# A change to a kernel

A Trainium2 kernel in raw Bass. Each change is traced through the code before it is run; then its result is given, and at the end why.

## The inputs

From the reference program:

~~~python
D_MODEL = 1024
BATCH = 1
SEQ = 256
DEPTH = 1
HEAD_DIM = 64
MOBA_HEADS = 8
NSA_HEADS = 8
NSA_KV_HEADS = 2
NSA_GROUP = NSA_HEADS // NSA_KV_HEADS
MIX_WIDTH = (MOBA_HEADS + NSA_HEADS) * HEAD_DIM
MOBA_BLOCK = 256
MOBA_TOPK = 3
NSA_CMP_LEN = 32
NSA_CMP_STRIDE = 16
NSA_SLC_BLOCK = 64
NSA_SLC_TOPN = 16
NSA_WINDOW = 512
NSA_BRANCHES = 3
N_EXPERTS = 32
TOP_K = 4
D_FF = D_MODEL
SWIGLU_LIMIT = 7.0
SWIGLU_ALPHA = 1.702
MOE_ROW_BLOCK = 256
Q_BLOCK = 64
RMS_EPS = 1e-5
NEG_BIG = -1e30
NSA_GATE_COLS = NSA_BRANCHES * NSA_HEADS
IN_COLS = 3 * MOBA_HEADS * HEAD_DIM + NSA_HEADS * HEAD_DIM + 2 * NSA_BRANCHES * NSA_KV_HEADS * HEAD_DIM + NSA_GATE_COLS
kernel_name = 'hybrid_moba_nsa_moe_alibi'
_drawn_inputs = setup_inputs
def setup_inputs(seed: int = 0) -> dict:
    key = jax.random.key(seed)
    k = jax.random.split(key, 20)
    hd, L = HEAD_DIM, NSA_CMP_LEN
    def nrm(kk, shape, scale):
        return jax.random.normal(kk, shape, jnp.float32) * scale
    return {
        'x': nrm(k[0], (BATCH, SEQ, D_MODEL), 1.0),
        'attn_norm_g': 1.0 + nrm(k[1], (DEPTH, D_MODEL), 0.02),
        'w_in': nrm(k[2], (DEPTH, D_MODEL, IN_COLS), D_MODEL ** -0.5),
        'cmp_pe_k': nrm(k[3], (DEPTH, L, hd), 0.1),
        'cmp_pe_v': nrm(k[4], (DEPTH, L, hd), 0.1),
        'cmp_w1_k': nrm(k[5], (DEPTH, L * hd, hd), (L * hd) ** -0.5),
        'cmp_w2_k': nrm(k[6], (DEPTH, hd, hd), hd ** -0.5),
        'cmp_w1_v': nrm(k[7], (DEPTH, L * hd, hd), (L * hd) ** -0.5),
        'cmp_w2_v': nrm(k[8], (DEPTH, hd, hd), hd ** -0.5),
        'w_out': nrm(k[9], (DEPTH, MIX_WIDTH, D_MODEL), MIX_WIDTH ** -0.5),
        'ffn_norm_g': 1.0 + nrm(k[10], (DEPTH, D_MODEL), 0.02),
        'w_router': nrm(k[11], (DEPTH, D_MODEL, N_EXPERTS), D_MODEL ** -0.5),
        'b_router': nrm(k[12], (DEPTH, N_EXPERTS), 0.01),
        'w_up': nrm(k[13], (DEPTH, N_EXPERTS, D_MODEL, 2 * D_FF), D_MODEL ** -0.5),
        'b_up': nrm(k[14], (DEPTH, N_EXPERTS, 2 * D_FF), 0.01),
        'w_down': nrm(k[15], (DEPTH, N_EXPERTS, D_FF, D_MODEL), D_FF ** -0.5),
        'b_down': nrm(k[16], (DEPTH, N_EXPERTS, D_MODEL), 0.01),
        'final_norm_g': 1.0 + nrm(k[17], (D_MODEL,), 0.02),
    }
def setup_inputs(seed=0):
    import zlib
    import numpy as np
    out = dict(_drawn_inputs(seed))
    spreads = {}
    factors = {'cmp_pe_k': 3.153, 'b_up': 8.0, 'b_down': 8.0, 'final_norm_g': 2.872}
    for name, (base, spread) in spreads.items():
        noise = np.random.default_rng([zlib.crc32(name.encode()), seed]).standard_normal(out[name].shape)
        drawn = base * np.exp(spread * noise) if base else spread * noise
        out[name] = __import__('jax').numpy.asarray(drawn.astype(out[name].dtype))
    for name, factor in factors.items():
        out[name] = (out[name] * factor).astype(out[name].dtype)
    return out
~~~

## The kernel

This version passes the check below. Parts that the changes do not touch are left out, as marked.

~~~python
from contextlib import ExitStack
import concourse.bass as bass
from concourse import mybir
P = 128
ALU = mybir.AluOpType
ACT = mybir.ActivationFunctionType
AX = mybir.AxisListType
F32 = mybir.dt.float32
I32 = mybir.dt.int32
U32 = mybir.dt.uint32
ds = bass.ds
TOK = 64
# ... lines 13 to 17 left out
def hybrid_layer(nc, x, attn_norm_g, w_in, cmp_pe_k, cmp_pe_v, cmp_w1_k, cmp_w2_k, cmp_w1_v, cmp_w2_v, w_out,
                 ffn_norm_g, w_router, b_router, w_up, b_up, w_down, b_down, final_norm_g, out):
    _, S, D = x.shape
    E = w_router.shape[2]
    F = w_down.shape[2]
    HD = 64
    H = 8
    G = 2
    HG = H // G
    NT = S // P
    KD = D // P
# ... lines 29 to 40 left out
    UNITS = 10
    PAIRS = UNITS // 2
# ... lines 43 to 49 left out
    UP_UNITS = 4
    DOWN_UNITS = 2
    EXPERT_UNITS = UP_UNITS + DOWN_UNITS
    HALVED = 2
    HALF_END = UNITS + EXPERT_UNITS * HALVED
    EXTRAS = (UNITS, 2 * UNITS + 1, 3 * UNITS + 2)
    slots = [("slc", 0), ("slc", 1), ("win", 0), ("win", 1), ("slc", 2), ("slc", 3), ("win", 2), ("win", 3),
             ("moba", 0), ("moba", 1), ("moba", 2), ("moba", 3)]
    NSLOT = len(slots)
# ... lines 59 to 65 stand in the diff
    ctx = ExitStack()
    with ctx:
        def sb(name, shape, dt=F32):
            return ctx.enter_context(nc.sbuf_tensor(name, shape, dt))
        def sem(name):
            return ctx.enter_context(nc.semaphore(name))
        ps = ctx.enter_context(nc.psum_tensor("ps", [P, 8, 512], F32))
        def spot(u):
# ... lines 74 to 80 stand in the diff
        mv = ring[:, spot(7), 3072:4096].rearrange("p (n d) -> p n d", n=2)
        xT = ring[:, spot(8), 0:2048].rearrange("p (k q) -> p k q", k=KD)
        tabs = ring[:, spot(8), 2048:4096].rearrange("p (h q) -> p h q", h=8)
        gfin = extra[:, 2048:3072]
        xs = extra[:, 0:2048].rearrange("p (n d) -> p n d", n=NT)
        xnT = extra[:, 0:2048].rearrange("p (k q) -> p k q", k=KD)
# ... lines 87 to 92 left out
        ident = sb("ident", [P, P])
        upper = sb("upper", [P, P])
        ones = sb("ones", [P, P])
        prm = ring[0:48, spot(7), 3072:3072 + P]
        gf_rows = ring[0:2, spot(7), 3200:3712]
        gf_rowsT = sb("gf_rowsT", [P, 4, 2])
# ... lines 99 to 103 left out
        w1k = ring[:, spot(9), 0:1024].rearrange("p (c j) -> p c j", j=HD)
        w1v = ring[:, spot(9), 1024:2048].rearrange("p (c j) -> p c j", j=HD)
        WORK = 5656
        work = sb("work", [P, WORK])
        at = [0]
# ... lines 109 to 136 left out
        at[0] = BUP_AT
        R = [carve(2 * LP * 15, 2, LP, 15) for _ in range(2)]
        hx = carve(64)
        assert at[0] <= BUP_AT + 1024
# ... lines 141 to 147 left out
        cz_r = cz.rearrange("p n (a g r c) -> p (n a) r g c", a=2, g=G, r=2)
        attention_end = at[0]
        at[0] = 0
# ... lines 151 to 154 left out
        x2T = extra[:, 2048:4096].rearrange("p (k q) -> p k q", k=KD)
        aside = work[:, 0:2048]
        av = t3
        iota_t = carve(128)
        lg = carve(72, 2, 36)
        lgx = carve(72, 2, 36)
# ... lines 161 to 166 stand in the diff
        trec = carve(2)
        M = carve(64, 2, 32)
        posp = carve(66, 2, 33)
        Wt = carve(66, 2, 33)
        assert at[0] == BUP_AT
# ... lines 172 to 174 left out
        eye2 = carve(32)
        pcol = carve(2)
        pm = carve(128, 2, 64)
        xg = carve(512)
        aT = yv.rearrange("p (a b) -> p a b", a=4)
        xgT = carve(512, 8, 64)
        dump = [xg, xgT.rearrange("p a b -> p (a b)")]
        cnt = carve(1)
        ecol = carve(1)
        more_k = carve(MORE)
        flag = carve(MORE)
# ... lines 186 to 197 stand in the diff
        cT = carve(256, 2, 128)
        br = cT[:, 0, 0:E]
        prmT = cT[:, 1, 0:48]
        gaT = prmT[:, 0:KD]
        gfT = prmT[:, KD:2 * KD]
# ... lines 203 to 205 left out
        TB = [4, 5]
        OB = [6, 7]
        XB = SB + OB
# ... lines 209 to 214 stand in the diff
        win_in = {c: [sem(f"{c}_in{u}") for u in range(4 if c == "nq" else 2)] for c in CHUNKS}
        wout_in = [sem(f"wout_in{n}") for n in range(2)]
        once_in = [sem(f"once_in{u}") for u in range(UNITS + 1)]
        place_in = [sem(f"place_in{u}") for u in range(UNITS)]
# ... lines 219 to 228 left out
        eye2_ready = sem("eye2_ready")
# ... lines 230 to 251 left out
        job_done = sem("job_done")
# ... lines 253 to 272 left out
        cexp_done = sem("cexp_done")
        cp_ready = sem("cp_ready")
        half_done = sem("half_done")
# ... lines 276 to 282 stand in the diff
        x2T_ready = sem("x2T_ready")
        m_ready = sem("m_ready")
        pm0_ready = sem("pm0_ready")
# ... lines 286 to 295 left out
        xg_done = sem("xg_done")
        xg_read = sem("xg_read")
        xgT_done = sem("xgT_done")
        xgT_read = sem("xgT_read")
        bias_used = sem("bias_used")
        up_used = sem("up_used")
# ... lines 302 to 336 left out
        def out_of(slot, m):
# ... lines 338 to 340 left out
            return ps[m * HD:(m + 1) * HD, OB[i // 2], (i % 2) * S:(i % 2) * S + S]
        def job_free(eng, name):
            j = job_at[name]
            if j >= 2:
                eng.wait_ge(bank_read[j % 2], j // 2)
        def wait_job_read(eng, *names):
            for n in names:
                eng.wait_ge(bank_read[job_at[n] % 2], job_at[n] // 2 + 1)
        def job_bank(name):
            return ps[:, PJ[job_at[name] % 2], :]
        def slot_of(g):
            return spot(g - sum(x < g for x in EXTRAS))
        def single(g):
            return extra[:, :] if g in EXTRAS else ring[:, slot_of(g), :]
# ... lines 355 to 359 left out
        def loaded_by(g):
            return once_in[UNITS] if g in EXTRAS else place_in[slot_of(g)]
        def arrivals(last):
            return sum(2 if UNITS <= g < HALF_END else 1 for g in same_place(last)
# ... lines 364 to 370 stand in the diff
        def pair_loaded(m, c, i):
            return m * 48 + 16 * ((3 * (LOOPED - PAIRED) + 3 * c + i) // PAIRS + 1)
        def pair_place(i):
            return ring[:, 2 * i:2 * i + 2, :].rearrange("p a n -> p (a n)")
        block = ctx.enter_context(nc.Block())
        @block.sync
        def _(sp):
            for n in range(NT):
                sp.dma_start(xt[:, n, :], x_v[n]).then_inc(x_in[n], 16)
            def load_win(c, half, lo, n, at):
                k = slice(4 * half, 4 * half + 4)
                place = ring[:, spot(CHUNKS.index(c)), 0:KD * chunk_width[c]].rearrange("p (k n) -> p k n", k=KD)
                sp.dma_start(place[:, k, at:at + n], win_v[:, k, lo:lo + n]).then_inc(win_in[c][half], 16)
            nq = ring[:, spot(CHUNKS.index("nq")), :].rearrange("p (k n) -> p k n", k=KD)
# ... lines 385 to 397 left out
            for c, lo in (("mq", 0), ("mk", 512), ("mv", 1024)):
                for half in range(2):
                    load_win(c, half, lo, 512, 0)
            def load_unit(e, u, place, loaded):
                part = slice(u % 2 * UNIT, u % 2 * UNIT + UNIT)
                if u < UP_UNITS:
                    sp.dma_start(place, up_v[ds(e, 1), u // 2].rearrange("a p f -> p (a f)")[:, part])\
                      .then_inc(loaded, 16)
                else:
                    sp.dma_start(place, down_v[ds(e, 1)].rearrange("a p f -> p (a f)")[:, part])\
                      .then_inc(loaded, 16)
            def half_of(place, half):
                return place[:, half * UNIT // 2:(half + 1) * UNIT // 2]
            def load_half(e, u, half, at, loaded):
                part = slice(u % 2 * UNIT + half * UNIT // 2, u % 2 * UNIT + (half + 1) * UNIT // 2)
                rows = up_v[ds(e, 1), u // 2] if u < UP_UNITS else down_v[ds(e, 1)]
                sp.dma_start(at, rows.rearrange("a p f -> p (a f)")[:, part]).then_inc(loaded, 16)
            def load_pair(e, i, place, loaded):
                if i < 2:
                    sp.dma_start(place, up_v[ds(e, 1), i].rearrange("a p f -> p (a f)")).then_inc(loaded, 16)
                else:
                    sp.dma_start(place, down_v[ds(e, 1)].rearrange("a p f -> p (a f)")).then_inc(loaded, 16)
# ... lines 420 to 429 stand in the diff
                    sp.wait_ge(job_done, job_at["cm1"] + 1)
                    for h in range(2):
                        sp.dma_start(wout_moba[:, h], w_out[0, 0:512, h * 512:(h + 1) * 512]
                                     .rearrange("(i p) n -> p i n", p=P)).then_inc(wout_in[1], 16)
                sp.wait_ge(job_done, job_at[last_job_of_chunk[c]] + 1)
                if u == 0:
                    load_half(0, 0, 0, half_of(single(0), 0), once_in[0])
                    load_half(1, 5, 1, half_of(single(UNITS + 1), 1), place_in[spot(0)])
                else:
                    load_unit(0, u, single(u), once_in[u])
# ... lines 440 to 450 stand in the diff
            load_half(0, 0, 1, aside, once_in[0])
            sp.wait_ge(half_done, 3)
            load_half(1, 3, 0, half_of(single(9), 0), once_in[9])
            sp.wait_ge(half_done, 5)
            load_half(1, 3, 1, half_of(single(9), 1), once_in[9])
            load_half(1, 4, 0, half_of(extra, 0), once_in[UNITS])
            sp.wait_ge(logits_done, 2)
            load_half(1, 4, 1, half_of(extra, 1), once_in[UNITS])
            sp.wait_ge(first_half_used, 1)
            load_half(1, 5, 0, half_of(single(UNITS + 1), 0), place_in[spot(0)])
            sp.wait_ge(first_half_used, 2)
            load_half(2, 0, 0, half_of(single(UNITS + 2), 0), place_in[spot(1)])
            used(1)
            load_half(2, 0, 1, half_of(single(UNITS + 2), 1), place_in[spot(1)])
            def half_used(g):
                b, u = g // EXPERT_UNITS, g % EXPERT_UNITS
                if u < UP_UNITS:
                    sp.wait_ge(first_half_used, b * UP_UNITS + u + 1)
                else:
                    sp.wait_ge(first_down_used, b * DOWN_UNITS + u - UP_UNITS + 1)
            for g in range(UNITS + 3, HALF_END):
                half_used(user_of_place(g))
                load_half(g // EXPERT_UNITS, g % EXPERT_UNITS, 0, half_of(single(g), 0), loaded_by(g))
# ... lines 474 to 478 left out
            def load_pairs(b, c):
                for i in range(3):
                    if i == 0:
                        sp.wait_ge(up_used, b * UP_UNITS + (4 - 2 * UP_UNITS))
                    elif i == 1:
                        sp.wait_ge(down_used, b * DOWN_UNITS + (2 - 2 * DOWN_UNITS))
                    else:
                        sp.wait_ge(up_used, b * UP_UNITS + (2 - UP_UNITS))
# ... lines 487 to 523 left out
        def _(pool):
# ... lines 525 to 553 left out
            for h in range(H):
                pool.tensor_scalar(ctab[:, :, 4 * (h % HG // 2) + 2 * (h // HG) + h % 2, :], cdist, nsa_slope[h], None,
                                   ALU.mult).then_inc(ctab_ready, 1)
# ... lines 557 to 581 left out
        def _(act):
# ... lines 583 to 604 left out
            def read_job(name):
                j = job_at[name]
                act.wait_ge(job_done, j + 1)
# ... lines 608 to 648 left out
            def read_pT(s, m):
# ... lines 650 to 652 left out
                act.activation(pT[:, m, :], ps[:, TB[m], 0:3 * P], ACT.Copy).then_inc(pT_read, 1)
            for s in range(NSLOT + 1):
# ... lines 655 to 663 left out
                if s == NSLOT - 1:
                    act.wait_ge(pv_done, NSLOT - 2)
                    act.activation(oT[:, 4:6, :], ps[:, OB[0], :].rearrange("p (k q) -> p k q", k=2), ACT.Copy)\
                       .then_inc(moba01_read, 1)
                for name in jobs_of_slot.get(s, []):
                    if name in by_act:
                        read_job(name)
                    if name == "cm2":
                        for a in range(2):
                            act.dma_start(bup[a * E:a * E + E, :], b_up[0, :, a * F:(a + 1) * F]).then_inc(bup_in, 16)
# ... lines 674 to 679 left out
                        act.wait_ge(cz_ready, 1)
                        act.activation(cz_h[:, :, :, 0:NC], cz_h[:, :, :, 0:NC], ACT.Exp, scale=-1.0)\
                           .then_inc(cexp_done, 1)
# ... lines 683 to 692 stand in the diff
                    act.wait_ge(squared[0], 3 + part)
                act.activation(dump[part][:, 0:hi - lo], xt[:, n, lo:hi], ACT.Square, accum_out=sq_sum[:, j, part:part + 1])\
                   .then_inc(squared[0], 1)
            def read_x2T(n, k0, k1, bank, turned):
                act.wait_ge(xT_ps, turned)
                act.activation(x2T[:, k0:k1, n * P:(n + 1) * P],
                               ps[:, bank, 0:(k1 - k0) * P].rearrange("p (k q) -> p k q", q=P), ACT.Copy)\
                   .then_inc(x2T_ready, 1)
# ... lines 701 to 708 left out
            square_part(3, 0, 1, 0, 512)
            read_x2T(1, 0, 4, PJ[0], 7)
            act.wait_ge(part_added, 4)
# ... lines 712 to 717 stand in the diff
            def read_xg(b):
                act.wait_ge(xg_done, b + 1)
                act.activation(xg.rearrange("q (j p) -> q j p", j=4),
                               ps[:, XG, :].rearrange("q (p j) -> q j p", j=4), ACT.Copy)\
                   .then_inc(xg_read, 1)
# ... lines 723 to 725 left out
            def read_rest(b, prev):
                act.wait_ge(cT_done, b + 1)
                if prev:
                    act.wait_ge(comb_done, b)
                act.activation(cT, ps[:, XG, 0:256].rearrange("p (n q) -> p n q", n=2), ACT.Copy).then_inc(cT_read, 1)
                act.wait_ge(aT_done, b + 1)
                act.activation(aT[:, 0:2, :], UP[:, 0, 0:256].rearrange("p (a q) -> p a q", a=2), ACT.Copy,
                               scale=1.0 / ALPHA)\
                   .then_inc(aT_read, 1)
                act.wait_ge(down_used, b * DOWN_UNITS + DOWN_UNITS)
                act.activation(yv, ps[:, XG, :], ACT.Copy).then_inc(y_read, 1)
            def select(b, e):
# ... lines 738 to 744 stand in the diff
            read_xg(1)
            read_rest(0, False)
            def run(i):
                select(i + 1, i + 1)
                silu(i)
                read_xg(i + 1)
# ... lines 751 to 754 left out
            act.activation(WT, ps[2 * E:3 * E, XTB, 128:384], ACT.Copy).then_inc(wT_read, 1)
# ... lines 756 to 761 left out
            act.activation(root[:, 5:6], ident[:, 0:1], ACT.Sqrt)
# ... lines 763 to 789 left out
            for half in range(2):
                h = slice(512 * half, 512 * half + 512)
                act.wait_ge(scaled_by_g, half + 1)
                act.activation(xs[:, 0, h], xs[:, 0, h], ACT.Copy, scale=rstd[:, 4:5]).then_inc(fin_act, 1)
        @block.tensor
        def _(pe):
# ... lines 796 to 806 left out
            pe.transpose(ps[:, TB[0], 0:8], prm[0:8, :], ident[0:8, 0:8]).then_inc(prmT_ps, 1)
# ... lines 808 to 833 left out
            def job(name):
# ... lines 835 to 885 left out
                elif name == "cm2":
                    pe.wait_ge(gelu_done, 2)
                    for g in range(G):
                        pe.matmul(b[g * HD:(g + 1) * HD, 0:NC], w2k, hTk[0:HD, g * NC:(g + 1) * NC],
                                  start=True, stop=True)
                    for g in range(G):
                        t = pe.matmul(b[:, 64 + g * HD:64 + (g + 1) * HD],
                                      hTv[HD:2 * HD, g].rearrange("p a n -> p (a n)"), w2v, start=True, stop=True)
                elif kind == "cs":
# ... lines 895 to 899 left out
                elif kind == "ct":
                    pe.wait_ge(cp_ready, 1)
                    for a in range(2):
                        for n in range(NT):
                            t = pe.transpose(b[:, a * S + n * P:a * S + (n + 1) * P],
                                             cz[:, n, a * P:(a + 1) * P], ident[:, :])
                elif kind == "om":
                    n, half = int(name[2]), int(name[3])
                    pe.wait_ge(nsa_read, 2)
                    t = project(b, n, half * 512, half * 512 + 512, 0)
# ... lines 910 to 921 stand in the diff
                kind, i = slots[s]
                if kind == "moba":
                    wait_job_read(pe, "mq%d" % (i // 2), "mk%d" % (i if i >= 2 else 0))
# ... lines 925 to 934 left out
            def turn(s):
                for m in range(2):
# ... lines 937 to 939 left out
                    for k in range(3):
                        t = pe.transpose(ps[:, TB[m], k * P:(k + 1) * P],
                                         z[:, (s % 2) * 2 + m, k * P:(k + 1) * P], ident[:, :])
                    t.then_inc(pT_done, 1)
            def values(s):
# ... lines 945 to 948 left out
                first = slots[s] in (("slc", 0), ("slc", 2), ("moba", 0), ("moba", 2), ("moba", 3))
                for m in range(2):
                    pe.matmul(out_of(s, m), head_of(s, m)[2](0), pT[:, m, 0:S], start=first, stop=True,
                              skip_group_check=True)
                for m in range(2):
                    t = pe.matmul(out_of(s, m)[:, P:S], head_of(s, m)[2](1), pT[:, m, S:S + P], start=False, stop=True,
                                  skip_group_check=True)
                t.then_inc(pv_done, 1)
            def compressed_values():
                wait_job_read(pe, "ct")
                for j in range(HG):
                    t = pe.matmul(ps[:, OB[j // 2], (j % 2) * S:(j % 2) * S + S], vc[:, j % 2, :], pcT[:, j // 2, :],
                                  start=False, stop=True, skip_group_check=True)
# ... lines 962 to 975 left out
            def turn_x2(n, ks, bank, added, read):
                pe.wait_ge(part_added, added)
# ... lines 978 to 989 stand in the diff
            def gather_tile(n):
                for h in range(2):
                    t = pe.matmul(ps[h * 64:(h + 1) * 64, XG, :], pm[:, n, :], xt[:, n, h * 512:(h + 1) * 512],
                                  start=(n == 0), stop=(n == 1), skip_group_check=True)
                return t
            def gather(b, first=False):
                pe.wait_ge(pm_ready, b + 1)
                if not first:
# ... lines 998 to 1000 left out
                t.then_inc(xg_done, 1)
            def gather_turn(b):
                pe.wait_ge(xg_read, b + 1)
                for j in range(4):
                    t = pe.transpose(ps[:, XTB, j * P:(j + 1) * P], xg[:, j * P:(j + 1) * P], ident[:, :])
                t.then_inc(xgT_done, 1)
            def up_bias(b, prev):
                pe.wait_ge(sel_ready, b + 1)
                if prev:
                    pe.wait_ge(aT_read, b * 2)
                for a in range(2):
                    for h in range(2):
                        t = pe.matmul(UP[h * 64:h * 64 + 64, a, :], sel[a * E:a * E + E],
# ... lines 1014 to 1033 stand in the diff
                                              row[:, a * 64:(a + 1) * 64, h, :],
                                              start=False, stop=(k == KD - 1), skip_group_check=True)
                            if last and k == KD - 1 and a == 0:
                                t.then_inc(half_up, 1)
                        if halves and j == 0:
                            t.then_inc(first_half_used, 1)
                    t.then_inc(up_used, 1)
            def combine_turn(b, ahead):
                pe.wait_ge(pw_ready, b + 1)
                pe.wait_ge(xg_read, b + 1 + ahead)
                for n in range(NT):
                    t = pe.transpose(ps[:, XG, n * P:(n + 1) * P], pw[:, n, :], ident[:, :])
                t.then_inc(cT_done, 1)
            def act_turn(b):
                pe.wait_ge(a_ready, b + 1)
                for j in range(4):
                    t = pe.transpose(UP[:, j // 2, (j % 2) * P:(j % 2 + 1) * P], av[:, j, :],
                                     ident[:, :])
                t.then_inc(aT_done, 1)
            def down(b, unit, last=False, halves=False):
                pe.wait_ge(aT_read, b * 2 + 2)
                pe.wait_ge(cT_read, b + 1)
                for u in range(DOWN_UNITS):
                    w = unit(UP_UNITS + u)
                    for j in range(4):
                        if last and (u, j) == (1, 2):
                            pe.wait_ge(last_half_in[UP_UNITS + u], 16)
                        for h in range(2):
                            t = pe.matmul(ps[h * 64:(h + 1) * 64, XG, :],
# ... lines 1063 to 1065 left out
                                          skip_group_check=True)
# ... lines 1067 to 1078 left out
            def in_pairs(m, c):
                def unit(u):
                    i = pair_at(c, u // 2)
                    pe.wait_ge(pair_in[i], pair_loaded(m, c, u // 2))
                    return ring[:, 2 * i + u % 2, :]
                return unit
            def in_singles(b):
                def unit(u):
                    pe.wait_ge(*single_in(EXPERT_UNITS * b + u))
                    return single(EXPERT_UNITS * b + u)
                return unit
# ... lines 1090 to 1100 left out
            def tables(b):
                pe.wait_ge(xgT_read, b + 1)
# ... lines 1103 to 1122 left out
            def down_bias():
                pe.wait_ge(late_in, 16)
                for n in range(NT):
                    for h in range(2):
                        pe.matmul(ps[:, OUT[n][h], :], WT[:, n * P:(n + 1) * P], bd[:, h * 512:(h + 1) * 512],
                                  start=False, stop=True, skip_group_check=True)
            def residual():
                for n in range(NT):
                    for h in range(2):
                        pe.matmul(ps[:, OUT[n][h], :], ident[:, :], xt[:, n, h * 512:(h + 1) * 512],
                                  start=False, stop=True, skip_group_check=True)
# ... lines 1134 to 1157 stand in the diff
            pe.wait_ge(m_ready, 2)
            pe.matmul(ps[:, PLACES[1], 0:E], upper[:], M[:, 1, :], start=False, stop=True).then_inc(pos_done, 1)
            keep_warm(2)
# ... lines 1161 to 1169 stand in the diff
            gather_turn(1)
            down(0, in_singles(0), halves=True)
            up(1, True, in_singles(1), halves=True)
            gather(2)
            combine(0, first=True)
            combine_turn(1, 1)
            act_turn(1)
            gather_turn(2)
            down(1, in_singles(1), halves=True)
            for b in range(2, LOOPED):
                run(b, in_singles(b) if b < PAIRED else in_pairs(0, b - LOOPED), halves=b < HALVED)
# ... lines 1181 to 1183 left out
            for b in range(TAIL, E - 1):
# ... lines 1185 to 1189 left out
                run(b, in_pairs((b - LOOPED) // CYCLE, (b - LOOPED) % CYCLE) if b < LATE else in_singles(b), table_read)
            last = in_singles(E - 1)
            up(E - 1, True, last, last=True)
# ... lines 1193 to 1198 left out
            with pe.If(more > 0):
                with pe.Fori(0, more) as o:
                    def over(u):
                        late = max(f for f in range(EXPERT_UNITS * E) if f not in EXTRAS and slot_of(f) == spot(6 + u))
                        pe.wait_ge(place_in[spot(6 + u)], o * 16 + (16 + 16 * arrivals(late)))
# ... lines 1204 to 1212 left out
        def _(dve):
# ... lines 1214 to 1229 left out
            def read_xT(b):
                n, half = b // 2, b % 2
                dve.wait_ge(xT_ps, b + 1)
                dve.tensor_tensor(xT[:, 4 * half:4 * half + 4, n * P:(n + 1) * P],
                                  ps[:, XB[b], :].rearrange("p (k q) -> p k q", k=4),
                                  gaT[:, 4 * half:4 * half + 4].unsqueeze(2).broadcast_to([P, 4, P]),
                                  ALU.mult).then_inc(xT_ready[half], 1)
# ... lines 1237 to 1245 left out
            dve.tensor_scalar(ident[:], cols, lane[:, 0:1], None, ALU.is_equal).then_inc(ident_ready, 1)
# ... lines 1247 to 1254 left out
            dve.tensor_tensor(rdiag, ident[:].unsqueeze(1).broadcast_to([P, NT, P]),
                              rstd[:, 0:2].unsqueeze(2).broadcast_to([P, NT, P]), ALU.mult).then_inc(rdiag_ready, 1)
            dve.wait_ge(prmT_ps, 2)
            dve.tensor_copy(prmT[:, 8:48], ps[:, TB[0], 8:48]).then_inc(prmT_ready, 1)
            dve.tensor_copy(gf_rowsT[:], ps[:, TB[0], 48:56].rearrange("p (j u) -> p j u", j=4)).then_inc(prmT_ready, 1)
# ... lines 1260 to 1263 left out
            for q in range(4):
                dve.tensor_tensor(xnT[:, 2 * q:2 * q + 2, :], xT[:, 2 * q:2 * q + 2, :],
                                  rrow.unsqueeze(1).broadcast_to([P, 2, S]), ALU.mult).then_inc(xnT_ready, 1)
            dve.wait_ge(job_done, job_at["nq0"] + 1)
            dve.scalar_tensor_tensor(out=nqT[:, 0:2, :], in0=job_bank("nq0").rearrange("p (a q) -> p a q", a=2),
                                     scalar=-HD ** -0.5, in1=rrow.unsqueeze(1).broadcast_to([P, 2, S]),
                                     op0=ALU.mult, op1=ALU.mult).then_inc(bank_read[0], 1)
            def gelu_tail():
# ... lines 1272 to 1275 left out
                dve.tensor_tensor(hTk[k, 0:30], hsq[k, 0:30], hx[k, 0:30], ALU.mult).then_inc(gelu_done, 1)
# ... lines 1277 to 1284 left out
            def compressed_softmax():
# ... lines 1286 to 1297 left out
                dve.tensor_tensor(cv, cv, crec.unsqueeze(3).broadcast_to([P, 2, H, NC]), ALU.mult).then_inc(cp_ready, 1)
# ... lines 1299 to 1324 left out
            for s in range(NSLOT + 1):
                if s == NSLOT - 2:
                    dve.wait_ge(router_in, 32)
                    dve.tensor_tensor(wr, wr, gfT.unsqueeze(2).broadcast_to([P, KD, E]), ALU.mult).then_inc(router_in, 1)
# ... lines 1329 to 1348 left out
                for name in jobs_of_slot.get(s, []):
# ... lines 1350 to 1352 left out
                    if name == "kcvc":
                        dve.wait_ge(job_done, j + 1)
# ... lines 1355 to 1365 left out
                    if name == "cm1":
                        dve.wait_ge(job_done, j + 1)
# ... lines 1368 to 1371 left out
                        dve.tensor_tensor(ht[:, 0:30], hsq[:, 0:30], hx[:, 0:30], ALU.mult).then_inc(gelu_t, 1)
                    if name == "cs":
                        dve.wait_ge(job_done, j + 1)
# ... lines 1375 to 1387 left out
                    if name[:2] == "om":
                        dve.wait_ge(job_done, j + 1)
                        add(int(name[2]), int(name[3]), PJ[j % 2]).then_inc(read, 1)
            pieces = ((0, 0, 512, 2), (0, 512, 1024, 3), (1, 0, 512, 4), (1, 512, 768, 5), (1, 768, 1024, 6))
            def add_piece(i):
                n, lo, hi, bank = pieces[i]
# ... lines 1394 to 1396 left out
            def top_of(n):
                dve.wait_ge(logits_done, n + 1)
                link(dve.scalar_tensor_tensor(out=lg[:, n, 0:E], in0=ps[:, LOGITS[n], 0:E],
                                              scalar=rstd[:, 2 + n:3 + n], in1=br, op0=ALU.mult, op1=ALU.add))
# ... lines 1401 to 1405 left out
            def place_of(n):
                dve.wait_ge(m_ready, n + 1)
                dve.wait_ge(pos_done, n + 1)
                link(dve.scalar_tensor_tensor(out=posp[:, n, 0:E], in0=ps[:, PLACES[n], 0:E],
                                              scalar=1.0, in1=M[:, n, :], op0=ALU.add, op1=ALU.mult))
            def pick_tile(n, place):
                return dve.tensor_scalar(pm[:, n, :], iota_t[:, 0:TOK], place(n), rstd[:, 2 + n:3 + n],
                                         ALU.is_equal, ALU.mult)
            def listed(e):
                return lambda n: posp[:, n, ds(e, 1)]
            add_piece(0)
            add_piece(1)
            mean(2, ((0, 4),))
# ... lines 1419 to 1424 stand in the diff
            dve.wait_ge(part_added, 5)
            dve.tensor_tensor_reduce(dump[1][:, 256:512], xt[:, 1, 768:1024], xt[:, 1, 768:1024], 1.0, 0.0,
                                     ALU.mult, ALU.add, sq_sum[:, 3, 2:3]).then_inc(squared[1], 1)
# ... lines 1428 to 1434 left out
            dve.tensor_tensor(tdiff, lg[:, :, 0:E], top[:, :, 0:1].broadcast_to([P, 2, E]), ALU.subtract)\
# ... lines 1436 to 1440 left out
            def weigh(b, e, place):
                for n in range(NT):
                    t = dve.tensor_scalar(pw[:, n, :], iota_t, place(n), Wt[:, n, ds(e, 1)], ALU.is_equal, ALU.mult)
                t.then_inc(pw_ready, 1)
            def read_xgT(b):
                dve.wait_ge(xgT_done, b + 1)
                dve.tensor_tensor(xgT.rearrange("p (h j) t -> p j h t", h=2),
                                  ps[:, XTB, :].rearrange("p (j h t) -> p j h t", j=4, h=2),
                                  gf_rowsT[:].unsqueeze(3).broadcast_to([P, 4, 2, 64]),
                                  ALU.mult).then_inc(xgT_read, 1)
            up_pairs = UP.rearrange("q a (p j w) -> q w j (a p)", j=4, w=2)
            def swiglu(b):
                dve.wait_ge(up_used, b * UP_UNITS + UP_UNITS)
# ... lines 1454 to 1457 left out
                dve.scalar_tensor_tensor(out=av, in0=t3, scalar=1.0, in1=t2, op0=ALU.add, op1=ALU.mult)\
                   .then_inc(a_ready, 1)
            def swiglu_last(b):
                lo, hi = slice(0, 64), slice(64, P)
                dve.wait_ge(half_up, 1)
                dve.tensor_scalar(t1[:, :, lo], up_pairs[:, 0][:, :, lo], 7.0, None, ALU.min).then_inc(last_swi, 1)
                dve.tensor_scalar(t3[:, :, lo], up_pairs[:, 1][:, :, lo], 7.0, -7.0, ALU.min, ALU.max)\
                   .then_inc(last_swi, 1)
                dve.wait_ge(up_used, b * UP_UNITS + UP_UNITS)
                dve.tensor_scalar(t1[:, :, hi], up_pairs[:, 0][:, :, hi], 7.0, None, ALU.min).then_inc(swi, 1)
                dve.tensor_scalar(t3[:, :, hi], up_pairs[:, 1][:, :, hi], 7.0, -7.0, ALU.min, ALU.max).then_inc(swi, 1)
                dve.wait_ge(last_swi, 2)
                dve.wait_ge(last_sig, 1)
                dve.scalar_tensor_tensor(out=av[:, :, lo], in0=t3[:, :, lo], scalar=1.0, in1=t2[:, :, lo],
                                         op0=ALU.add, op1=ALU.mult).then_inc(last_swi, 1)
# ... lines 1473 to 1475 left out
                dve.scalar_tensor_tensor(out=av[:, :, hi], in0=t3[:, :, hi], scalar=1.0, in1=t2[:, :, hi],
                                         op0=ALU.add, op1=ALU.mult).then_inc(a_ready, 1)
            def read_aT(b):
                dve.wait_ge(aT_done, b + 1)
# ... lines 1480 to 1491 stand in the diff
            link(dve.reciprocal(trec, tsum))
            dve.tensor_tensor(Wt[:, :, 0:E], texp, trec.unsqueeze(2).broadcast_to([P, 2, E]), ALU.mult)\
               .then_inc(w_ready, 1)
            dve.wait_ge(xg_done, 1)
# ... lines 1496 to 1503 left out
            dve.wait_ge(xg_done, 2)
# ... lines 1505 to 1508 left out
            def listing(i):
                dve.wait_ge(cT_done, i)
                weigh(i, i, listed(i))
                dve.wait_ge(xg_done, i + 1)
# ... lines 1513 to 1522 left out
            def over_ranks():
# ... lines 1524 to 1532 left out
                dve.tensor_scalar(Re[0:E], Rk[0:E], ecol[0:E], None, ALU.mult).then_inc(rsel_ready, 1)
# ... lines 1534 to 1556 left out
            with dve.If(more > 0):
                with dve.Fori(0, more) as o:
                    e = dve.value_load(ovi[0:1, ds(o, 1)], min_val=0, max_val=E - 1)
                    dve.wait_ge(xg_done, o + E)
# ... lines 1561 to 1573 left out
            def scale_by_g(half):
                h = slice(512 * half, 512 * half + 512)
                dve.wait_ge(squared[0], 7 + half)
                dve.tensor_tensor(xs[:, 0, h], total(0, half), gfin[:, h], ALU.mult).then_inc(scaled_by_g, 1)
            def finish(half):
                h = slice(512 * half, 512 * half + 512)
                dve.scalar_tensor_tensor(out=xs[:, 1, h], in0=total(1, half), scalar=rstd[:, 5:6],
                                         in1=gfin[:, h], op0=ALU.mult, op1=ALU.mult).then_inc(fin_dve, 1)
# ... lines 1582 to 1608 left out
~~~

## The check

Each version is built for the chip and then run in the instruction-level simulator with its race detector on. The run must end, and the outputs must be finite and agree with the reference within bounds. A version can fail by a data race, a semaphore race, a deadlock, NaN or inf, wrong values, a read of memory that it has not written, or a refusal by the build. The simulator fills memory that was never written with NaN and refuses most reads of bytes that still belong to an earlier tile. The race detector takes semaphore waits and drains, with what follows from them, as order. Queue order serves between TensorE's matmuls and transposes, except in the row-tile case below; on another engine it does not order a compute instruction's write after an earlier compute instruction's read, whatever the distance. It also counts as data races, when nothing orders them, two engines on one PSUM bank and 32-partition quadrant, reads included; two matmuls from different row tiles of one tiling mode into one bank and quadrant; and two Pool instructions in which different Q7 cores both read or both write the same 16 partitions, the cores being counted from each operand's start partition. A wait on an engine's compute instruction covers its earlier compute instructions. Most reads of SBUF or PSUM bytes last written under another tensor's name are refused, padding included.

## Change 1, to the kernel above

~~~diff
--- before.py
+++ after.py
@@ -59,7 +59,7 @@
     NSA_SLOTS = 8
     pre_jobs = ["nq0", "kskw", "vn0"]
     jobs_of_slot = {0: ["vn1", "nq1"], 1: ["kcvc"], 2: ["mq0"], 3: ["mk0", "cm1"], 4: ["mv0", "cm2"], 5: ["mv1", "cs"],
-                    6: ["mq1"], 7: ["mk2", "ct"], 8: ["mk3"], 9: ["om00"], 10: ["om01"], 11: ["om10"], 12: ["om11"]}
+                    6: ["mq1"], 7: ["mk2", "ct"], 8: ["mk3"], 9: ["om00"], 10: ["om10"], 11: ["om01"], 12: ["om11"]}
     jobs = pre_jobs + [n for s in sorted(jobs_of_slot) for n in jobs_of_slot[s]]
     job_at = {n: i for i, n in enumerate(jobs)}
     last_job_of_chunk = {"vn": "vn1", "nq": "nq1", "kk": "kcvc", "mv": "mv1", "mq": "mq1", "mk": "mk3"}
@@ -74,7 +74,7 @@
             return (u + UNITS - 1) % UNITS
         ring = sb("ring", [P, UNITS, UNIT])
         extra = sb("extra", [P, UNIT])
-        wout_nsa = ring[:, spot(6), :].rearrange("p (k d) -> p k d", k=4)
+        wout_nsa = ring[:, spot(6), :].rearrange("p (h k d) -> p h k d", h=2, k=4)
         wout_moba = ring[:, spot(9), :].rearrange("p (h k d) -> p h k d", h=2, k=4)
         mqT, mkT, nqT = (ring[:, spot(7), i * 1024:(i + 1) * 1024].rearrange("p (a q) -> p a q", a=4)
                          for i in range(3))
@@ -161,6 +161,7 @@
         WT = work[2 * E:3 * E, at[0] - 144:at[0] + 112]
         top = carve(16, 2, 8)
         top4 = carve(16, 2, 8)
+        splits = [None, work[:, at[0]:at[0] + P]]
         tdiff = carve(64, 2, 32)
         texp = carve(64, 2, 32)
         tsum = carve(2)
@@ -186,12 +187,14 @@
         nflag = carve(1)
         rank = carve(MORE)
         iota_o = carve(NOV)
+        split0 = work[:, at[0]:at[0] + P]
         Rsel = carve(MORE * NOV, MORE, NOV)
         Rk = carve(NOV)
         Re = carve(NOV)
         Rb = carve(NOV)
         ovt = carve(2 * NOV + 1)
         ovi = carve(2 * NOV + 1).bitcast(I32)
+        splits[0] = split0
         at[0] = max(at[0], attention_end)
         pw = carve(256, 2, 128)
         wr = pw.rearrange("p n t -> p (n t)").rearrange("p (k e) -> p k e", e=E)
@@ -209,6 +212,8 @@
         XG, XTB = 0, 1
         UP = ps[:, 2:4, :]
         LOGITS = [7, 2]
+        COLUMNS = [7, 4]
+        FIRST = [4, 5, 6, 7]
         PLACES = [3, 5]
         OUT = [[4, 5], [6, 7]]
         x_in = [sem(f"x_in{n}") for n in range(NT)]
@@ -276,7 +281,11 @@
         table_done = sem("table_done")
         first_half_used = sem("first_half_used")
         first_down_used = sem("first_down_used")
+        first_copied = sem("first_copied")
+        first_turned = sem("first_turned")
         first_xgT = sem("first_xgT")
+        columns_done = sem("columns_done")
+        columns_read = [sem(f"columns_read{n}") for n in range(2)]
         logits_done = sem("logits_done")
         td_ready = sem("td_ready")
         te_ready = sem("te_ready")
@@ -364,7 +373,7 @@
                        if UNITS <= g <= last and not EXPERT_UNITS * PAIRED <= g < EXPERT_UNITS * LATE)
         def single_in(g):
             if g < UNITS:
-                return once_in[g], 32 if g in (0, 8, UNITS - 1) else 16
+                return once_in[g], 32 if g in (0, 6, 8, UNITS - 1) else 16
             return loaded_by(g), 16 * arrivals(g)
         def pair_at(c, i):
             return (slot_of(EXPERT_UNITS * LOOPED) // 2 + 3 * c + i) % PAIRS
@@ -420,10 +429,11 @@
             sp.dma_start(wr, w_router.rearrange("o (k p) e -> p (o k) e", p=P)).then_inc(router_in, 16)
             sp.dma_start(br, b_router[0:1, :].partition_broadcast(P).rearrange("p o e -> p (o e)"))\
               .then_inc(router_in, 16)
-            for g in range(G):
-                sp.dma_start(wout_nsa[g * HD:(g + 1) * HD],
-                             w_out[0, 512 + g * 256:512 + (g + 1) * 256, :].rearrange("(j d) n -> d j n", d=HD))\
-                  .then_inc(wout_in[0], 16)
+            for h in range(2):
+                for g in range(G):
+                    sp.dma_start(wout_nsa[g * HD:(g + 1) * HD, h],
+                                 w_out[0, 512 + g * 256:512 + (g + 1) * 256, h * 512:(h + 1) * 512]
+                                 .rearrange("(j d) n -> d j n", d=HD)).then_inc(wout_in[0], 16)
             for u, c in enumerate(CHUNKS):
                 if c == "mv":
                     load_half(1, 2, 0, half_of(single(8), 0), once_in[8])
@@ -440,11 +450,13 @@
             def used(g):
                 b, u = g // EXPERT_UNITS, g % EXPERT_UNITS
                 if u < UP_UNITS:
-                    sp.wait_ge(up_used, b * UP_UNITS + u + 1)
+                    sp.wait_ge(up_used, b * UP_UNITS + u + (b > 0))
                 else:
                     sp.wait_ge(down_used, b * DOWN_UNITS + u - UP_UNITS + 1)
+            sp.wait_ge(job_done, job_at["om10"] + 1)
+            load_half(1, 0, 0, half_of(single(6), 0), once_in[6])
             sp.wait_ge(job_done, job_at["om11"] + 1)
-            load_unit(1, 0, single(6), once_in[6])
+            load_half(1, 0, 1, half_of(single(6), 1), once_in[6])
             sp.wait_ge(pv_done, NSLOT)
             load_unit(1, 1, single(7), once_in[7])
             load_half(1, 2, 1, half_of(single(8), 1), once_in[8])
@@ -683,10 +695,10 @@
             act.wait_ge(pv_done, NSLOT)
             act.activation(oT[:, 7, :], ps[:, SB[1], 0:S], ACT.Copy).then_inc(moba3_read, 1)
             act.activation(root[:, 5:6], ident[:, 0:1], ACT.Sqrt)
-            for a in range(2):
+            for a in range(4):
                 act.activation(eye2[a * E:a * E + E, :], ident[a * E:a * E + E, a * E:a * E + E], ACT.Copy)\
                    .then_inc(eye2_ready, 1)
-            act.wait_ge(eye2_ready, 2)
+            act.wait_ge(eye2_ready, 4)
             act.activation(sel[0:2 * E], eye2[0:2 * E, 0:1].broadcast_to([2 * E, TOK]), ACT.Copy).then_inc(sel_ready, 1)
             def square_part(j, part, n, lo, hi):
                 if j == 3:
@@ -712,6 +724,8 @@
             square_part(3, 1, 1, 512, 768)
             read_x2T(1, 4, 6, PJ[1], 8)
             read_x2T(1, 6, 8, PJ[0], 9)
+            act.wait_ge(columns_done, 2)
+            act.activation(splits[1], ps[:, COLUMNS[1], P:2 * P], ACT.Copy).then_inc(columns_read[1], 1)
             take_root(3)
             act.wait_ge(td_ready, 1)
             act.activation(texp, tdiff, ACT.Exp).then_inc(te_ready, 1)
@@ -738,7 +752,11 @@
                 act.wait_ge(bias_used, b)
                 act.activation(sel[0:2 * E], eye2[0:2 * E, ds(e, 1)].broadcast_to([2 * E, TOK]), ACT.Copy)\
                    .then_inc(sel_ready, 1)
-            read_xg(0)
+            act.wait_ge(xg_done, 1)
+            for i in range(2):
+                act.activation(xg.rearrange("q (j p) -> q j p", j=4)[:, i::2],
+                               ps[:, XG, :].rearrange("q (p j) -> q j p", j=4)[:, i::2], ACT.Copy)\
+                   .then_inc((first_copied, xg_read)[i], 1)
             act.activation(root[:, 5:6], ident[:, 0:1], ACT.Silu)
             select(1, 1)
             silu(0)
@@ -910,12 +928,12 @@
                 t.then_inc(job_done, 1)
             def project(dst, n, lo, hi, k0, done=None):
                 for k in range(k0, k0 + 4):
-                    pe.wait_ge(wout_in[k // 4], 32)
+                    pe.wait_ge(wout_in[k // 4], 32 if k >= 4 else 64)
                     if k >= 4:
                         pe.wait_ge({4: moba01_read, 5: moba01_read, 6: moba2_read, 7: moba3_read}[k], 1)
                     t = pe.matmul(dst, oT[:, k, n * P:(n + 1) * P],
-                                  wout_nsa[:, k, lo:hi] if k < 4 else
-                                  wout_moba[:, lo // 512, k % 4, lo % 512:lo % 512 + hi - lo],
+                                  (wout_nsa if k < 4 else wout_moba)[:, lo // 512, k % 4,
+                                                                     lo % 512:lo % 512 + hi - lo],
                                   start=(k == k0), stop=(k == k0 + 3), skip_group_check=True)
                 return t
             def scores(s):
@@ -978,12 +996,23 @@
                 if read:
                     pe.wait_ge(x2T_ready, read)
                 transposes(xt, n, ks, bank)
+            def columns(n, ks, ready, end):
+                pe.wait_ge(x2T_ready, ready)
+                for k in ks:
+                    g = k % 4 * E
+                    t = pe.matmul(ps[g:g + E, COLUMNS[n], P:2 * P], wr[:, k, :], x2T[:, k, n * P:(n + 1) * P],
+                                  start=(k < 4), stop=(k + 4 >= end), skip_group_check=True)
+                return t
             def route(n, ks, ready):
                 pe.wait_ge(x2T_ready, ready)
                 for k in ks:
-                    t = pe.matmul(ps[:, LOGITS[n], 0:E], x2T[:, k, n * P:(n + 1) * P], wr[:, k, :],
-                                  start=(k == 0), stop=(k == KD - 1), skip_group_check=True)
-                return t
+                    pe.matmul(ps[:, LOGITS[n], 0:E], x2T[:, k, n * P:(n + 1) * P], wr[:, k, :],
+                              start=(k == ks[0]), stop=False, skip_group_check=True)
+            def fold(n, start):
+                pe.wait_ge(columns_read[n], 1)
+                pe.wait_ge(eye2_ready, 4)
+                pe.matmul(ps[:, LOGITS[n], 0:E], splits[n], eye2[:, :], start=start, stop=True, skip_group_check=True)\
+                  .then_inc(logits_done, 1)
             def keep_warm(n):
                 for _ in range(n):
                     pe.matmul(ps[:, OUT[0][0], 0:P], ident[:, :], ones[:], start=True, stop=True)
@@ -1014,20 +1043,29 @@
                                       bup[a * E:a * E + E, :].rearrange("e (p h x) -> e p h x", h=2, x=8)[:, :, h, :],
                                       start=True, stop=False, skip_group_check=True)
                 t.then_inc(bias_used, 1)
-            def up(b, prev, unit, first=False, last=False, halves=False):
-                if not first:
-                    up_bias(b, prev)
-                pe.wait_ge(*((first_xgT, 1) if first else (xgT_read, b + 1)))
+            def up_first(unit):
+                for i, k in enumerate((0, 2, 3, 4, 5, 6, 7, 1)):
+                    if i < 3:
+                        pe.wait_ge(first_xgT, i + 1)
+                    elif k == 5:
+                        pe.wait_ge(xgT_read, 1)
+                    row = aside if k == 1 else unit(k // 2)[:, k % 2 * 2 * F:(k % 2 + 1) * 2 * F]
+                    row = row.rearrange("k (p h x) -> k p h x", h=2, x=8)
+                    for a in range(2):
+                        for h in range(2):
+                            t = pe.matmul(UP[h * 64:h * 64 + 64, a, :], xgT[:, k, :], row[:, a * 64:(a + 1) * 64, h, :],
+                                          start=False, stop=(k == 1), skip_group_check=True)
+                    t.then_inc(first_half_used if k % 2 == 0 else up_used, 1)
+            def up(b, prev, unit, last=False, halves=False):
+                up_bias(b, prev)
+                pe.wait_ge(xgT_read, b + 1)
                 for u in range(UP_UNITS):
-                    if first and u == 2:
-                        pe.wait_ge(xgT_read, b + 1)
                     w = unit(u)
                     for j in range(2):
                         k = 2 * u + j
                         if last and k == KD - 1:
                             pe.wait_ge(last_half_in[u], 16)
-                        row = aside if first and k == 1 else w[:, j * 2 * F:(j + 1) * 2 * F]
-                        row = row.rearrange("k (p h x) -> k p h x", h=2, x=8)
+                        row = w[:, j * 2 * F:(j + 1) * 2 * F].rearrange("k (p h x) -> k p h x", h=2, x=8)
                         for a in range(2):
                             for h in range(2):
                                 t = pe.matmul(UP[h * 64:h * 64 + 64, a, :], xgT[:, k, :],
@@ -1134,24 +1172,26 @@
             project(ps[:, 2, :], 0, 0, 512, 4).then_inc(half_done, 1)
             project(ps[:, 3, :], 0, 512, 1024, 4).then_inc(half_done, 1)
             project(ps[:, 4, :], 1, 0, 512, 4).then_inc(half_done, 1)
-            wait_job_read(pe, "om10", "om11")
+            wait_job_read(pe, "om01", "om11")
             turn_x2(0, range(0, 4), PJ[0], 1, 0)
             turn_x2(0, range(4, 8), PJ[1], 2, 0)
             project(ps[:, 5, 0:256], 1, 512, 768, 4).then_inc(half_done, 1)
             pe.wait_ge(router_in, 33)
-            route(0, range(0, 4), 1)
-            route(0, range(4, 8), 2).then_inc(logits_done, 1)
+            columns(0, range(0, 4), 1, 8)
+            columns(0, range(4, 8), 2, 8).then_inc(columns_done, 1)
             turn_x2(1, range(0, 4), PJ[0], 3, 1)
+            fold(0, True)
             project(ps[:, 6, 0:256], 1, 768, 1024, 4).then_inc(half_done, 1)
             turn_x2(1, range(4, 6), PJ[1], 4, 2)
-            route(1, range(0, 4), 3)
+            columns(1, range(0, 4), 3, 6)
             pe.wait_ge(m_ready, 1)
             pe.wait_ge(const_ready, 7)
             pe.matmul(ps[:, PLACES[0], 0:E], upper[:], M[:, 0, :], start=True, stop=True).then_inc(pos_done, 1)
             pe.matmul(ps[:, PLACES[1], 0:E], ones[:], M[:, 0, :], start=True, stop=False)
             turn_x2(1, range(6, 8), PJ[0], 5, 3)
-            route(1, range(4, 6), 4)
-            route(1, range(6, 8), 5).then_inc(logits_done, 1)
+            columns(1, range(4, 6), 4, 6).then_inc(columns_done, 1)
+            route(1, range(6, 8), 5)
+            fold(1, False)
             pe.wait_ge(bup_in, 32)
             pe.wait_ge(pm0_ready, 1)
             gather_tile(0)
@@ -1161,9 +1201,13 @@
             pe.wait_ge(pm_ready, 1)
             gather_tile(1).then_inc(xg_done, 1)
             up_bias(0, False)
-            gather_turn(0)
-            keep_warm(3)
-            up(0, False, in_singles(0), first=True, halves=True)
+            pe.wait_ge(first_copied, 1)
+            for i, j in enumerate((0, 2, 3, 1)):
+                if i == 2:
+                    pe.wait_ge(xg_read, 1)
+                pe.transpose(ps[:, FIRST[j], 0:P], xg[:, j * P:(j + 1) * P], ident[:, :])\
+                  .then_inc(first_turned if i < 3 else xgT_done, 1)
+            up_first(in_singles(0))
             gather(1, first=True)
             combine_turn(0, 1)
             act_turn(0)
@@ -1419,6 +1463,8 @@
             add_piece(2)
             invert(2)
             add_piece(3)
+            dve.wait_ge(columns_done, 1)
+            dve.tensor_copy(splits[0], ps[:, COLUMNS[0], P:2 * P]).then_inc(columns_read[0], 1)
             dve.wait_ge(iotas_ready, IOTAS)
             top_of(0)
             add_piece(4)
@@ -1480,12 +1526,12 @@
                 dve.tensor_scalar(aT[:, 2:4, :], UP[:, 1, 0:256].rearrange("p (a q) -> p a q", a=2), 1.0 / ALPHA, None,
                                   ALU.mult)\
                    .then_inc(aT_read, 1)
-            for half in range(2):
-                dve.wait_ge(xgT_done, 1)
-                dve.tensor_tensor(xgT[:, 4 * half:4 * half + 4, :],
-                                  ps[:, XTB, :].rearrange("p (j h t) -> p j h t", j=4, h=2)[:, :, half, :],
-                                  gf_rowsT[:, :, half:half + 1].broadcast_to([P, 4, TOK]),
-                                  ALU.mult).then_inc((first_xgT, xgT_read)[half], 1)
+            for i, j in enumerate((0, 2, 3, 1)):
+                dve.wait_ge(*((first_turned, i + 1) if i < 3 else (xgT_done, 1)))
+                dve.tensor_tensor(xgT.rearrange("p (h j) t -> p j h t", h=2)[:, j],
+                                  ps[:, FIRST[j], 0:P].rearrange("p (h t) -> p h t", h=2),
+                                  gf_rowsT[:, j, :].unsqueeze(2).broadcast_to([P, 2, TOK]),
+                                  ALU.mult).then_inc(first_xgT if i < 3 else xgT_read, 1)
             dve.wait_ge(te_ready, 1)
             link(dve.tensor_tensor(texp, texp, M, ALU.mult))
             link(dve.tensor_reduce(tsum, texp, AX.X, ALU.add))
~~~

### Trace

1. The hunks, in order.
- Jobs: `om10` and `om01` swap slots 10 and 11. `job_at`: om00=16, om10=17, om01=18, om11=19.
- `wout_nsa` becomes `[p, h, k, d]` in `ring[spot(6)]`.
- `splits[1]` is 128 words of `work` over `tdiff`/`texp`. `split0` is 128 words from `Rsel` on.
- Banks `COLUMNS=[7,4]`, `FIRST=[4,5,6,7]`, plus five new semaphores.
- `single_in(6)` waits for 32.
- `wout_nsa` loads in four DMAs, and `project` waits for 64.
- `used`: the up threshold drops by one.
- Unit 6 loads in two halves, after om10 and after om11.
- `eye2` is written for four blocks and waited at 4.
- ACT copies bank 4 into `splits[1]`, and reads xg(0) in two parts.
- PE gains `columns`, `fold`, `up_first` and a changed `route`. The first turn goes into `FIRST`.
- DVE copies bank 7 into `splits[0]` and reads `FIRST[j]`.

2. `wout_nsa`. Two h times two g gives 4×16=64, which matches the wait. om00 and om10 have half 0 and read h=0, which is `half_of(single(6),0)`. om10 is job 17, so `job_done>=18` covers both readers before the first half load. The second half waits for om11 (20). Two halves give `once_in[6]`=32, as `single_in` now expects.

3. PJ banks. `wait_job_read(pe,"om01","om11")` waits for `bank_read[0]>=10` and `bank_read[1]>=10`, the last job in each bank. The values equal the old ones, since jobs 18 and 19 are named as before. The DVE `add` takes n and half from the name, so the swap carries through.

4. `columns`. Chunk k goes to partitions `k%4*32`, 32 wide, columns 128:256. These are column tiles in different quadrants, all from row tile 0. Each k<4 has `start=True`. The Trainium skill, PSUM — Partial Sum Buffer, states that a first matmul clears the written-bits of the whole bank, but only on the quadrants it writes. The four groups are therefore independent. For tile 0, k=4..7 add. For tile 1, k=4,5 add onto quadrants 0 and 1 of bank 4. No other start reaches bank 4 in between: the neighbours write PJ, bank 3 and bank 5.

5. Bank 7, tile 0. The old `route(0)` wrote this bank at the same point, so earlier readers were ordered already. DVE copies after `columns_done>=1`. `fold(0,True)` waits for `columns_read[0]`, then writes columns 0:32. `top_of(0)` waits for `logits_done`. The fold computes out[t,e]=Σp splits[p,t]·eye2[p,e], with eye2[a·32+i,e]=δ, which is the sum of four partials. The value is right.

6. Is there a cycle? DVE order is `add_piece(3)`, then the wait on `columns_done` 1. `add_piece(3)` needs `half_done` 4 (bank 5), which PE issues before `columns(0)`. `columns(0)` needs `x2T_ready` 2 from ACT, which depends on the tile-0 turns. `turn_x2(1,0:4)` needs `part_added` 3, which DVE gives earlier. `fold(0)` precedes the bank-6 projection that `add_piece(4)` needs, and the DVE copy stands before that piece. On ACT, `columns_done` 2 needs only `x2T_ready` 4, issued before the wait. No loop forms.

7. Bank 4, tile 1. Piece 2 is read from bank 4 by DVE. `turn_x2(1,range(0,4),..,3,1)` waits for `part_added>=3` before `columns(1)` writes, which orders that write. ACT reads bank 4 after `columns_done` 2. The next writer is `keep_warm(2)` into `OUT[0][0]`=4, issued after `fold(1)`, which waited for `columns_read[1]`.

8. Bank 2. `route(1,range(6,8))` starts at k=6 over 128 partitions, k=7 adds, and `fold(1,False)` adds the partials of k=0..5. All eight chunks are counted once. Piece 0's read of bank 2 lies under `part_added>=3`.

9. Are the `splits` bytes free?
- `splits[1]` is read by `fold(1)`. `tdiff` is written after `top_of(1)`, which waits for `logits_done` 2. `texp` is written after `td_ready`. Both overwrites follow the read.
- Could `aside=work[:,0:2048]` cover them? `tdiff` is written while `aside` is still unread, so it lies outside `aside`.
- Earlier attention users of those words: ACT's write follows `columns_done` 2. That comes after `part_added` 4, `moba3_read` and the last job reads, so it follows the attention work on PE and DVE and ACT's last attention copy.
- `split0` is written by DVE after `columns_done` 1, which follows `x2T_ready` 2 and `part_added` 2, and the same chain holds.
- The writers of `Rsel`, `Rk` and the values of MORE and NOV are left out. The printed `over_ranks` comes long after `logits_done` 1 on DVE.
- All of these views are slices of `work`, so no name changes.

10. `eye2`. Blocks a=2,3 start at partitions 64 and 96 with 32 partitions each. ACT waits for 4 before `sel`, and PE waits for 4 in `fold`. Earlier readers of those words on partitions 64:128 lie before `pv_done`=NSLOT. No other wait on `eye2_ready` is printed.

11. First gather read. ACT waits for `xg_done` 1, then copies j=0,2 (`first_copied`) and then j=1,3 (`xg_read`). PE order (0,2,3,1) takes j=0,2 after `first_copied` and j=3,1 after `xg_read`. `xg_read` still rises once. A wait on it covers the first copy, so `gather(1)` overwriting XG stays ordered through PE's wait at i=2.

12. `FIRST` banks.
- Bank 4 was last read by ACT (step 7).
- Banks 5, 6 and 7 were last read by `place_of(1)`, `add_piece(4)` and `top_of(0)`. All are DVE reads that precede `pm_ready` 1, which PE waits for before `gather_tile(1)`.
- Each DVE read has its own bank and waits for its own transpose: `first_turned` 1..3, then `xgT_done` 1.
- The removed `keep_warm(3)` would have written bank 4, and it carried no wait.
- `combine(0)` reuses banks 4–7 after `xgT_read` 1, the last DVE read, which covers the earlier three.

13. `up_first`. Slice j writes xgT k=j and k=4+j. The order runs: k=0 waits `first_xgT` 1 (j=0), k=2 waits 2, k=3 waits 3. k=4 comes from j=0. k=5 waits `xgT_read` (j=1), and 6, 7, 1 are then ready. `unit(0)` waits `once_in[0]>=32`, which includes `aside`.

14. Counts.
- `first_half_used` rises on k=0,2,4,6, four times in the old order.
- `up_used` rises on k=3,5,7,1: value 1 frees unit 1, 2 frees unit 2, 3 frees unit 3, and 4 frees `aside`. `swiglu(0)` waits for 4, so all matmuls are done.
- For b=0, `used(u)` waits for u, so `used(1)` waits for 1, which is k=3. Correct.
- For b>0, does 4b+u+1 hold? `(b > 0)` adds 1, so it is unchanged. This corrects step 1: only b=0 drops.
- `used(0)` would wait for 0, but unit 0's place is refilled under `first_half_used` 1 and its upper half never held expert-0 data.

15. Weighing. No fault is shown by the printed lines. The riskiest new access is the PE reuse of bank 4 after ACT's `splits[1]` copy, closed by `pe.wait_ge(columns_read[n], 1)` in `fold`. Next is `split0` over bytes whose writers are left out. The forecast is a pass.

Verdict before the run: it passes the check (chance of passing: 75 in 100).

### Result

The version passed the check. It also gave the right result on a Trainium2 chip.

## Why change 1 passed

A near version failed with a data race:

~~~text
PsumBankConflict: PSUM bank conflict (core 0): PE WRITE(ps) and the earlier Activation READ(ps) both use PSUM bank 2, partitions 0-31, and nothing orders them: the earlier instruction is Activation instruction #130 and engine PE is only synchronized with Activation instructions through #129.
Prior Instruction I-781 : ACT Activation wait:S[columns_done]>=2 out=[dt.float32@work_set+2352:[[5656, 128], [1, 128]]] in=[dt.float32@ps_set+1152:[[4096, 128], [1, 128]], 0, 1, 0] func=ActivationFunctionType.Copy  update:S[columns_read1]++1
[cut]
~~~

From that version to this one (the hunks that bear on the fault; 4 others are left out):

~~~diff
--- before.py
+++ after.py
@@ -213,4 +213,6 @@
         UP = ps[:, 2:4, :]
         LOGITS = [7, 2]
+        COLUMNS = [7, 4]
+        FIRST = [4, 5, 6, 7]
         PLACES = [3, 5]
         OUT = [[4, 5], [6, 7]]
@@ -724,5 +726,5 @@
             read_x2T(1, 6, 8, PJ[0], 9)
             act.wait_ge(columns_done, 2)
-            act.activation(splits[1], ps[:, LOGITS[1], P:2 * P], ACT.Copy).then_inc(columns_read[1], 1)
+            act.activation(splits[1], ps[:, COLUMNS[1], P:2 * P], ACT.Copy).then_inc(columns_read[1], 1)
             take_root(3)
             act.wait_ge(td_ready, 1)
@@ -997,5 +1001,5 @@
                 for k in ks:
                     g = k % 4 * E
-                    t = pe.matmul(ps[g:g + E, LOGITS[n], P:2 * P], wr[:, k, :], x2T[:, k, n * P:(n + 1) * P],
+                    t = pe.matmul(ps[g:g + E, COLUMNS[n], P:2 * P], wr[:, k, :], x2T[:, k, n * P:(n + 1) * P],
                                   start=(k < 4), stop=(k + 4 >= end), skip_group_check=True)
                 return t
~~~

The tight place is tile 1's router logits. ACT copies the partials into `splits[1]` after `columns_done` 2. Meanwhile PE issues `route(1, range(6, 8), 5)` into `ps[:, LOGITS[n], 0:E]`, bank 2, having waited only for `x2T_ready` 5. Nothing orders the two. `COLUMNS = [7, 4]` keeps them apart: ACT reads bank 4 while PE writes bank 2. `fold` then joins them behind `pe.wait_ge(columns_read[n], 1)`.

The near version put the partials in `ps[g:g + E, LOGITS[n], P:2 * P]` and copied them from there. The message's `ps_set+1152` is 2×512+128: bank 2, column 128. The copy is Activation #130, and PE is synchronized only through #129. That fits `read_x2T(1, 6, 8, PJ[0], 9)`, issued just before the copy. The PE write is not named; it is likely `route`'s first matmul.

The rule comes from the message and from the Trainium skill, PSUM — Partial Sum Buffer: two engines on one bank and quadrant collide even on disjoint columns. The near version on a chip: not run.

Tile 0 still uses one bank for both, since `COLUMNS[0]` and `LOGITS[0]` are 7. It holds because tile 0 has no `route` call, and `fold(0, True)` waits for `columns_read[0]` before writing.

The trace in hindsight. Steps 7 and 8 decided it, tracing banks 4 and 2 separately. Neither tested `route` against ACT's copy, and step 15 ranked a later reuse of bank 4 first.

False:
- Step 1, "om00=16, om10=17, om01=18, om11=19": 17, 18, 19, 20.
- Step 2, "`job_done>=18`" and "om11 (20)": 19 and 21.
- Step 3, "`bank_read[0]>=10`" and "jobs 18 and 19": 11, for jobs 19 and 20.

None of these changes a conclusion, since the waits go by name.

Two more steps are false. Step 1, "the up threshold drops by one", holds only for b=0, as step 14 corrects. Step 6, "`columns_done` 2 needs only `x2T_ready` 4", misses PE's earlier waits on `m_ready` 1, `const_ready` 7 and `part_added` 5. The run ended, so these waits close no loop.

On left-out lines: step 4 (`PJ`'s banks), steps 6–8 (`add_piece`'s body), step 9 (`Rsel`, `Rk`) and step 12 (`pm_ready`). The pass settles the `split0` doubt for these inputs. The near run's `work_set+2352` lies past `aside`'s 2048 words.

To carry over. When a PSUM read by ACT or DVE is added in the middle of a PE sequence, list every matmul issued between the increment that releases the read and PE's wait on that read. Check that none writes the same bank and quadrant, whatever its columns.
